# A change to a kernel

A Trainium2 kernel in raw Bass. Each change is traced through the code before it is run; then its result is given, and at the end why.

## The inputs

From the reference program:

~~~python
D_MODEL = 1024
BATCH = 1
SEQ = 512
DEPTH = 1
DEC_BATCH = 8
DEC_SEQ = 1
PAST_LEN = 2048
PAGE_SIZE = 128
N_HEADS = 8
HEAD_DIM = 128
N_KV_HEADS = 2
Q_GROUP = N_HEADS // N_KV_HEADS
ATTN_WIDTH = N_HEADS * HEAD_DIM
IDX_HEADS = 16
IDX_DIM = 64
TOPK_MAX = 256
Q_BLOCK = 128
D_INNER = 2 * D_MODEL
SSM_HEAD_DIM = 64
SSM_HEADS = D_INNER // SSM_HEAD_DIM
SSM_GROUPS = 8
HEADS_PER_GROUP = SSM_HEADS // SSM_GROUPS
D_STATE = 128
CONV_W = 4
CONV_DIM = D_INNER + 2 * SSM_GROUPS * D_STATE
CHUNK = 128
D_FF = -(-(-(-8 * D_MODEL // 3)) // 256) * 256
EPS = 1e-6
SPLIT_SIZES = (ATTN_WIDTH, N_KV_HEADS * HEAD_DIM, N_KV_HEADS * HEAD_DIM,
               IDX_HEADS * IDX_DIM, IDX_DIM, IDX_HEADS,
               D_INNER, CONV_DIM, SSM_HEADS, D_MODEL, D_MODEL)
D_IN_PROJ = (ATTN_WIDTH + 2 * N_KV_HEADS * HEAD_DIM + IDX_HEADS * IDX_DIM + IDX_DIM + IDX_HEADS
             + D_INNER + CONV_DIM + SSM_HEADS + 2 * D_MODEL)
F32 = jnp.float32
~~~

The reference program's inputs, by name, type and shape:

~~~text
x_prompt: float32 [1, 512, 1024]
x_sample: float32 [8, 1, 1024]
cache_k: float32 [1, 160, 128, 2, 128]
cache_v: float32 [1, 160, 128, 2, 128]
cache_idx_k: float32 [1, 160, 128, 64]
state_ssm: float32 [1, 8, 32, 64, 128]
state_conv: float32 [1, 8, 3, 4096]
page_table: int32 [8, 16]
norm1_w: float32 [1, 1024]
w_in: float32 [1, 1024, 10864]
idx_ln_w: float32 [1, 64]
idx_ln_b: float32 [1, 64]
conv_w: float32 [1, 4, 4096]
conv_b: float32 [1, 4096]
dt_bias: float32 [1, 32]
a_log: float32 [1, 32]
d_skip: float32 [1, 32]
ssm_norm_w: float32 [1, 2048]
w_attn_br: float32 [1, 1024, 1024]
w_ssm_br: float32 [1, 2048, 1024]
w_out: float32 [1, 1024, 1024]
norm2_w: float32 [1, 1024]
w_ffn_gate: float32 [1, 1024, 2816]
w_ffn_up: float32 [1, 1024, 2816]
w_ffn_down: float32 [1, 2816, 1024]
normf_w: float32 [1024]
~~~

## The kernel

This version passes the check below. Parts that the changes do not touch are left out, as marked.

~~~python
from contextlib import ExitStack
import concourse.bass as bass
from concourse import mybir
from concourse.alu_op_type import AluOpType as ALU
ACT = mybir.ActivationFunctionType
AX = mybir.AxisListType
# ... lines 7 to 12 stand in the diff
NB = 8
T = SEQ + NB
TH = T // 2
KT = D // P
# ... lines 17 to 19 left out
PAST = 2048
PAGE = 128
NPG = PAST // PAGE
NG = 8
NS = 128
# ... lines 25 to 27 left out
TOPK = 256
TOPK_P = 128
EPS = 1e-6
LOW = -3.0e38
MASK = -1.0e30
OPEN = 1
# ... lines 34 to 41 left out
NK = 1043
# ... lines 43 to 50 left out
def build(nc, x_prompt, x_sample, cache_k, cache_v, cache_idx_k, state_ssm, state_conv, page_table,
# ... lines 52 to 56 left out
    with ExitStack() as ctx:
        def sb(name, shape, dt=F32):
            return ctx.enter_context(nc.sbuf_tensor(name, shape, dt))
        sems = {}
        def S(name):
            if name not in sems:
                sems[name] = ctx.enter_context(nc.semaphore(name))
            return sems[name]
# ... lines 65 to 70 left out
        cst = sb("cst", [P, NK])
# ... lines 72 to 79 left out
        ps = ctx.enter_context(nc.psum_tensor("ps", [P, 8, 512], F32))
        ident, ones = cst[:, K_ID:K_ID + P], cst[:, K_ONE:K_ONE + P]
        blk64, tri, cbias = cst[:, K_BLK:K_BLK + P], cst[:, K_TRI:K_TRI + P], cst[:, K_CB:K_CB + P]
# ... lines 83 to 105 left out
        smp, k1 = W(keep, PAST + 1)
        sel_idx, k1 = W(k1, TOPK)
        small, k1 = W(k1, T)
        dtT = small[0:32, :]
        acT, k1 = W(k1, T)
# ... lines 111 to 132 left out
        drelu, at = W(at, 16)
# ... lines 134 to 137 left out
        dsc, at = W(at, NB * 2 * 8)
# ... lines 139 to 164 left out
        PB = [(4, 0), (4, 128), (4, 256), (5, 0), (5, 128), (5, 256), (6, 0), (6, 128), (6, 256), (6, 384)]
        amx = sb("amx", [P, 4])
        anm = sb("anm", [P, 4])
        asum = sb("asum", [P, 4])
        rt = sb("rt", [P, 5])
# ... lines 170 to 176 stand in the diff
        def R(off, *shape):
# ... lines 178 to 188 left out
        st, sa = W(sa, 2, NB, NS)
        Y, sa = W(sa, 2, T)
        th, sa = W(sa, 2, T)
        thz, sa = W(sa, 2, T)
        sqg, sa = W(sa, 2, T)
# ... lines 194 to 210 left out
        def G(*shape):
            nonlocal so
            n = 1
            for d in shape:
                n *= d
            v = smallg[:, so:so + n]
            so += n
            if len(shape) == 2:
                v = v.rearrange("p (a b) -> p a b", b=shape[1])
            if len(shape) == 3:
                v = v.rearrange("p (a b c) -> p a b c", b=shape[1], c=shape[2])
            return v
        cw = G(24)
        dtg, atg = G(4, 4), G(4, 4)
        sct = G(4, 24)
# ... lines 226 to 233 stand in the diff
        KV, da = W(da, 2, 16, 256)
# ... lines 235 to 240 left out
        pos, da = W(da, 16)
# ... lines 242 to 272 left out
        sq2s[0] = sq2s[1] = [sq2[:, 0, :], sq2[:, 1, :]]
# ... lines 274 to 279 stand in the diff
        GM_SLOTS = [0, 1, 2, 5]
# ... lines 281 to 295 left out
        SUMS_MIX, SUMS_XN, SUMS_HID = 0, 16, 32
# ... lines 297 to 303 stand in the diff
        POS_READ, LROW_READY, DEXP_DONE, PTD_READY = 1, 2, 3, 4
# ... lines 305 to 345 left out
        def load(sp, slot, src, freed=None, col=0):
# ... lines 347 to 386 left out
        def root_norm(act, e, n):
            act.wait_ge(S("norm_summed"), e + 1)
            for rows, cols in ((P, slice(0, 4)), (NB, slice(4, 5))):
                act.activation(rt[0:rows, cols], ps[0:rows, 6, cols], ACT.Sqrt, scale=1.0 / n,
                               bias=eps[0:rows, 0:1]).then_inc(S("norm_root"), 1)
# ... lines 392 to 414 left out
        def rms_dve(v, i, e, w_col):
            recip_norm(v, e)
            v.wait_ge(S("norm_copied"), 2 * e + 2)
            for k in range(KT):
                v.scalar_tensor_tensor(xn[:, k, :], xT[:, k, :], vec[:, w_col + k:w_col + k + 1], rbcs[i],
# ... lines 420 to 426 stand in the diff
            sp.sem_inc(S("sout_out"), OPEN)
            sp.dma_start(cst[:, 0:2 * P], consts[:, 0:2 * P]).then_inc(S("ident_in"), 16)
# ... lines 429 to 435 stand in the diff
                r += n
            sp.dma_start(tapload, conv_w[0].rearrange("i (n p) -> (i n) p", p=P)).then_inc(S("vecs_in"), 16)
            with nc.allow_non_contiguous_dma(reason="a few small vectors"):
                for i, v in enumerate((dt_bias, a_log)):
                    sp.dma_start(hvec[0:32, i:i + 1], v[0].rearrange("(p o) -> p o", o=1)).then_inc(S("vecs_in"), 16)
                for i, v in enumerate((idx_ln_w, idx_ln_b)):
                    for h in range(2):
                        sp.dma_start(ilv[64 * h:64 * h + 64, i:i + 1],
                                     v[0].rearrange("(p o) -> p o", o=1)).then_inc(S("vecs_in"), 16)
                sp.dma_start(dskload[0:2, 0:16], d_skip[0].rearrange("(j k) -> k j", k=2)).then_inc(S("vecs_in"), 16)
# ... lines 446 to 455 left out
                load(sp, 3 + s, w_block(w_in, (3 + s) * 256), N_QKV + 2 * s + 2)
# ... lines 457 to 467 stand in the diff
            sp.wait_ge(S("kvtok_copied"), 5)
# ... lines 469 to 493 left out
            def store_state(g):
                sp.wait_ge(S("state_new"), 2 * g + 2)
                for j in range(2):
                    sp.dma_start(ssm_sample[0].rearrange("b (j h) p n -> (h p) j b n", h=2)[
                        :, bass.ds(2 * g + j, 1)].rearrange("p o b n -> p (o b) n"), st[:, j]).then_inc(S("state_out"), 16)
            def store_conv(g):
                sp.wait_ge(S("ctok_ready"), g + 1)
                for o, c, n in ((0, 256 * g, 256), (256, DI + P * g, P), (384, DI + NG * P + P * g, P)):
                    sp.dma_start(conv_prompt[0, 0][:, bass.ds(c, n)], ctok[0:3, o:o + n]).then_inc(S("ctok_out"), 16)
                    sp.dma_start(conv_sample[0, :, 2, :][:, bass.ds(c, n)], ctok[3:11, o:o + n]).then_inc(S("ctok_out"), 16)
            def store_prompt_state(g):
                sp.wait_ge(S("sout_ready"), g + 1)
                sp.dma_start(ssm_prompt[0, 0].rearrange("h p n -> (h p) n").rearrange("(j q) n -> q j n", q=P)[
                    :, bass.ds(2 * g, 2)], sout).then_inc(S("sout_out"), 16)
            for _ in group_weights(0):
# ... lines 509 to 516 stand in the diff
            load_conv(0)
# ... lines 518 to 520 left out
            def group_io(g, more, last=False):
# ... lines 522 to 529 left out
                if not last:
                    sp.wait_ge(S("state_out"), 32 * g + 32)
# ... lines 532 to 544 left out
            def load_sbr(it, freed):
                load(sp, SBR_SLOTS[it][0], w_block(w_ssm_br, it * 256), freed[0])
                load(sp, SBR_SLOTS[it][1], w_block(w_ssm_br, it * 256, k0=D), freed[1])
# ... lines 548 to 553 stand in the diff
            sp.wait_ge(S("h_done"), 4 * NG)
# ... lines 555 to 560 stand in the diff
            for it in range(4):
# ... lines 562 to 578 left out
            for p in range(1, 4):
                for i, slot in enumerate(DOWN_SLOTS[p % 2]):
                    load_after(sp, Q_DOWN - 1 if p == 1 else Q_DOWN + p - 2, slot,
                               w_block(w_ffn_down, 256 * p, k0=D * i, kt=(8, 8, 6)[i]))
            for b in range(4):
                sp.wait_ge(S("y_ready"), 2 * b + 2)
# ... lines 585 to 591 stand in the diff
            sp.wait_ge(S("sout_out"), 16 * NG + OPEN)
        @block.tensor
        def _(pe):
# ... lines 595 to 609 left out
            def decode_scores(pe):
# ... lines 611 to 646 left out
            pe.sem_inc(S("idx_done"), TILE)
            for name in ("dec_done", "p_turned", "o_done", "logits_done"):
                pe.sem_inc(S(name), OPEN)
            pe.wait_ge(S("ident_in"), 16)
            for b in range(4):
# ... lines 652 to 654 left out
                for k in range(KT):
                    mm = pe.transpose(ps[:, 2 * (b % 2) + k // 4, (k % 4) * P:(k % 4 + 1) * P],
                                      xtok[:, b, k * P:(k + 1) * P], ident)
                mm.then_inc(S("x_turned"), 1)
            pe.wait_ge(S("xs_in"), 16)
            for k in range(KT):
                mm = pe.transpose(ps[:, 5, k * NB:(k + 1) * NB], xstok[0:NB, k * P:(k + 1) * P], ident[0:NB, 0:NB])
# ... lines 662 to 669 stand in the diff
                      stop=True).then_inc(S("tensor_mark"), 1)
# ... lines 671 to 680 left out
            pe.transpose(ps[0:NPG, 6, 0:NB], pgf[0:NB, 0:NPG], ident[0:NB, 0:NB]).then_inc(S("tensor_mark"), 1)
# ... lines 682 to 717 left out
            for b in range(5):
                n, bank = (P, 5 + b % 2) if b < 4 else (NB, 5)
# ... lines 720 to 724 left out
            def group_tile(g, i, k0=0, k1=KT):
                s, j = i // 2, i % 2
                if k0:
                    pass
                elif i == 2:
                    pe.wait_ge(S("bc_in"), 32 * g + 32)
                elif j == 0:
                    pe.wait_ge(w_in_slot[s], 16 * (g + F_SSM[s]) + 16)
                dense(pe, 6 * g + N_SSM + i, j, block_of(s, j), xns, k0=k0, k1=k1)
# ... lines 734 to 741 left out
            def values(i, kv):
                for b in range(4):
                    pe.wait_ge(S("p_ready"), 4 * i + b + 1)
                    for c in range(b + 1):
                        n = AT[b] // P + c
                        bank, col = PB[n]
# ... lines 748 to 777 left out
            def step_aux(g, prev):
# ... lines 779 to 782 left out
                for i in range(4):
                    mm = pe.transpose(ps[0:11, 5, i * P:(i + 1) * P], raw[:, i, SEQ:SEQ + 11], ident)
                mm.then_inc(S("ctok_done"), 1)
                for i in range(4):
                    mm = pe.transpose(ps[:, 4, i * 24:(i + 1) * 24], scl[:, i * P:(i + 1) * P], ident[0:24, 0:24])
                if prev:
# ... lines 789 to 794 stand in the diff
            def step_turn(g, prev):
                pe.wait_ge(S("ctok_ready"), g + 1)
                pe.wait_ge(S("silu_done"), 4 * g + 3)
                for c in range(4):
                    pe.transpose(ps[:, 5, c * P:(c + 1) * P], xc[:, 2, c * P:(c + 1) * P], ident)
# ... lines 800 to 823 left out
            def step_y(g, c):
# ... lines 825 to 835 left out
                                  start=False, stop=True)
# ... lines 837 to 847 stand in the diff
                if prev:
                    spread_norm(pe, g)
                step_turn(g, prev)
                D(2)
                step_decode(g)
# ... lines 853 to 860 stand in the diff
                    D(5, 5, 8)
                step_y(g, 2)
                step_y(g, 3)
                if not more:
# ... lines 865 to 871 stand in the diff
                group(g, True, True)
            group(NG - 1, True, False)
# ... lines 874 to 879 stand in the diff
            def sbr(it, j):
# ... lines 881 to 883 left out
                dense(pe, SBR_TILES[it] + j, j, block_of(slots[0], j) + block_of(slots[1], j),
# ... lines 885 to 895 stand in the diff
            pe.wait_ge(S("norm_copied"), 2 * NG + 2)
            pe.wait_ge(S("decode_read"), POS_READ)
            pe.wait_ge(S("vector_mark"), QK_NEW_READY)
            pe.matmul(ps[0:64, 7, TOPK:TOPK + 1], qk_new.rearrange("p b h -> p (b h)"), ones[:, 0:1],
# ... lines 900 to 985 left out
            def head(q, sums=None):
# ... lines 987 to 1045 left out
        def _(act):
# ... lines 1047 to 1130 left out
            for b in range(5):
                n, bank = (P, 5 + b % 2) if b < 4 else (NB, 5)
                act.wait_ge(S("kv_turned"), b + 1)
                act.activation(kvtok[0:n, b, :], ps[0:n, bank, :], ACT.Copy).then_inc(S("kvtok_copied"), 1)
            with act.Fori(0, NH // 2) as k:
                for i in (2 * k, 2 * k + 1):
                    for b in range(4):
                        act.wait_ge(S("neg_max"), 4 * i + b + 1)
                        l = lg[:, AT[b]:AT[b] + EXT[b]]
                        act.activation(l, l, ACT.Exp, scale=SCALE, bias=anm[:, b:b + 1],
                                       accum_out=asum[:, b:b + 1]).then_inc(S("exp_done"), 1)
# ... lines 1142 to 1150 left out
            def tile_in(g, i):
# ... lines 1152 to 1158 left out
                else:
                    j = i - 4
                    z = ssm_o[:, bass.ds(2 * g + j, 1), :].rearrange("p o (h t) -> p (o h) t", h=2)
                    act.activation(two(thz[:, j, :]), tile_out(j), ACT.Tanh, scale=0.5).then_inc(S("thz_ready"), 1)
                    act.activation(z, tile_out(j), ACT.Copy, scale=0.5).then_inc(S("dense_read"), 1)
            def gate_ahead(i):
                if i < 2:
                    act.wait_ge(S("ctok_done"), NG)
# ... lines 1167 to 1176 stand in the diff
                    act.wait_ge(S("y_done"), 4 * g)
                abc = decays[c % 2]
                for r in range(4):
                    act.activation(M2[:, c % 2, r * P:(r + 1) * P], abc[:, r * P:(r + 1) * P], ACT.Relu, scale=-1.0,
                                   bias=atg[:, c, r:r + 1]).then_inc(S("E_relu"), 1)
                act.activation(Cx2[:, c % 2, :], abc, ACT.Exp).then_inc(S("abc_read"), 1)
                act.wait_ge(S("E_relu"), 16 * g + 4 * c + 4)
                act.activation(M2[:, c % 2, :], M2[:, c % 2, :], ACT.Exp, scale=-1.0).then_inc(S("E_ready"), 1)
                if c < 2 or more:
                    act.wait_ge(S("abc_read"), 4 * g + c + 1)
# ... lines 1187 to 1191 left out
            def group(g, prev, more):
                for i in range(4):
                    act.wait_ge(S("cw_ready"), 3 * g + 3)
                    act.activation(xc[:, i, 0:SEQ], raw[:, i, 0:SEQ], ACT.Identity, scale=cw[:, 5 * i:5 * i + 1],
                                   bias=cw[:, 5 * i + 4:5 * i + 5]).then_inc(S("tap0"), 1)
# ... lines 1197 to 1255 left out
            act.wait_ge(S("sout_out"), 16 * NG - 16 + OPEN)
            act.activation(sout, ps[:, 4, P:3 * P].rearrange("p (j n) -> p j n", n=P), ACT.Copy).then_inc(S("sout_ready"), 1)
            def gate_tile(n, j, free):
# ... lines 1259 to 1261 left out
                act.activation(two(gate[:, j, :]), tile_out(j), ACT.Tanh, scale=0.5).then_inc(S("dense_read"), 1)
            def sbr(it, j):
                act.wait_ge(S("dense_done"), SBR_TILES[it] + 1 + j)
                if it:
# ... lines 1266 to 1276 stand in the diff
            for b in range(NB):
# ... lines 1278 to 1282 left out
            act.wait_ge(S("tensor_mark"), LK_TURNED)
            act.activation(lrow[0:64, :], ps[0:64, 7, 0:TOPK + 1], ACT.Copy).then_inc(S("decode_read"), 1)
            act.wait_ge(S("vector_mark"), DMAX_READY)
            act.activation(lrow[0:64, :], lrow[0:64, :], ACT.Exp, scale=SCALE, bias=dmax,
                           accum_out=dsum).then_inc(S("decode_read"), 1)
# ... lines 1288 to 1325 left out
            for i in range(11):
# ... lines 1327 to 1334 left out
                for j in range(2):
# ... lines 1336 to 1338 left out
                    act.activation(gate[:, j, :], h[j], ACT.Tanh, scale=0.5).then_inc(S("gate_read"), 1)
# ... lines 1340 to 1348 left out
                    act.activation(dst[:, h * 512:(h + 1) * 512], ps[0:n, 2 * (b % 2) + h, :], ACT.Copy).then_inc(S("y_ready"), 1)
# ... lines 1350 to 1356 stand in the diff
            for b in range(5):
                v.wait_ge(S("norm_squared"), b + 1)
                dst, src = (sqsum[:, b * P:(b + 1) * P], sqx[b % 2]) if b < 4 else (sqsum[:, SEQ:T], sqxs)
                v.tensor_reduce(dst, src.rearrange("p k t -> p t k"), AX.X, ALU.add).then_inc(S("squares_added"), 1)
# ... lines 1361 to 1365 left out
            chain = Chain(v, S("dt_steps"))
# ... lines 1367 to 1434 left out
            for b in (1, 2, 3):
                d = sc[:, X0[b] + b * P:X0[b] + (b + 1) * P]
                v.scalar_tensor_tensor(d, cbias, -LOW / -MASK, d, ALU.mult, ALU.add).then_inc(S("sc_ready"), 1)
            v.wait_ge(S("sc_ready"), 3)
# ... lines 1439 to 1445 stand in the diff
                    v.wait_ge(S("dec_done"), OPEN + 2 * k + o + 1)
                    v.wait_ge(S("dsc_ready"), OPEN + 2 * k + o)
                    v.scalar_tensor_tensor(drs.rearrange("p (a h) -> p a h", h=IH),
                                           ps[:, 6 + o, 0:P].rearrange("p (a h) -> p a h", h=IH), 0.0,
                                           wbc[:, bass.ds(k, 1), :].broadcast_to((P, 8, IH)),
                                           ALU.max, ALU.mult).then_inc(S("drs_done"), 1)
                    v.wait_ge(S("drs_done"), OPEN + 2 * k + o + 1)
                    v.tensor_reduce(dsc[:, bass.ds(16 * k + 8 * o, 8)], drs.rearrange("p (a h) -> p a h", h=IH),
                                    AX.X, ALU.add).then_inc(S("dsc_ready"), 1)
            def prompt_round(r):
                for b in (1, 2, 3):
                    v.wait_ge(S("top_cut"), OPEN + 3 * r)
                    v.sem_inc(S("pad"), 1)
# ... lines 1459 to 1461 left out
                    v.sem_inc(S("pad"), 1)
# ... lines 1463 to 1475 left out
            with v.Fori(0, NH) as i:
                for b in range(4):
                    if b == 0:
                        v.wait_ge(S("p_turned"), OPEN + 4 * i)
                    v.wait_ge(S("logits_done"), OPEN + 4 * i + b + 1)
                    v.sem_inc(S("pad"), 1)
                    mask = cbias if b == 0 else sc[:, X0[b]:X0[b] + EXT[b]]
                    v.tensor_tensor_reduce(lg[:, AT[b]:AT[b] + EXT[b]], ps[:, b, 0:EXT[b]], mask, 1.0, LOW,
                                           ALU.add, ALU.max, amx[:, b:b + 1]).then_inc(S("logits_read"), 1)
                    v.wait_ge(S("logits_read"), OPEN + 4 * i + b + 1)
# ... lines 1486 to 1492 left out
            v.wait_ge(S("o_done"), OPEN + NH)
# ... lines 1494 to 1516 stand in the diff
                    v.wait_ge(S("dense_read"), 6 * g + N_SSM + 5 + j)
                    z = ssm_o[:, bass.ds(2 * g + j, 1), :].rearrange("p o t -> p (o t)")
# ... lines 1519 to 1525 left out
            def group(g, prev, more):
                if prev:
                    v.wait_ge(S("abc_read"), 4 * g)
                    v.wait_ge(S("Y_ready"), 2 * g)
# ... lines 1530 to 1535 stand in the diff
                        for i in (2 * pair, 2 * pair + 1):
                            v.wait_ge(S("tap%d" % (t - 1)), 4 * g + i + 1)
                            v.scalar_tensor_tensor(xc[:, i, 0:SEQ], raw[:, i, t:t + SEQ], cw[:, 5 * i + t:5 * i + t + 1],
                                                   xc[:, i, 0:SEQ], ALU.mult,
# ... lines 1540 to 1552 stand in the diff
                for c in range(2):
                    v.tensor_tensor(xdt[:, 2 * c:2 * c + 2, :].rearrange("p c (r q) -> p c r q", q=64),
                                    ps[:, 6 + c, :].rearrange("p (c r q) -> p c r q", r=4, q=64),
                                    dtg[:, 2 * c:2 * c + 2, :].unsqueeze(3).broadcast_to((P, 2, 4, 64)),
                                    ALU.mult).then_inc(S("xdt_ready"), 1)
                v.wait_ge(S("wexp_ready"), g + 1)
                v.wait_ge(S("xdt_ready"), 2 * g + 2)
# ... lines 1560 to 1566 stand in the diff
                v.wait_ge(S("bcast_done"), 2 * g + 1)
                for j in range(2):
# ... lines 1569 to 1575 left out
                    v.tensor_tensor(st[:, j], st[:, j], t2, ALU.add).then_inc(S("state_new"), 1)
                v.wait_ge(S("bcast_done"), 2 * g + 2)
                for j in range(2):
# ... lines 1579 to 1581 left out
                    v.tensor_tensor(t2, ps[:, 4:6, :].rearrange("p k (b n) -> p (k b) n", n=NS), st[:, j],
                                    ALU.mult).then_inc(S("C_used"), 1)
                    v.wait_ge(S("C_used"), 2 * g + j + 1)
                    v.tensor_reduce(ys[:, j, :], t2, AX.X, ALU.add).then_inc(S("ys_ready"), 1)
# ... lines 1586 to 1592 stand in the diff
                    v.wait_ge(S("y_done"), 4 * g + c + 1)
# ... lines 1594 to 1596 left out
                    else:
                        v.tensor_tensor(hT.rearrange("p (r q) -> p r q", q=64), hT.rearrange("p (r q) -> p r q", q=64),
                                        ealast_all[:, bass.ds(4 * g, 4), c:c + 1].broadcast_to((P, 4, 64)),
# ... lines 1600 to 1609 stand in the diff
                    v.wait_ge(S("ys_ready"), 2 * g + j + 1)
                    v.scalar_tensor_tensor(Y[:, j, SEQ:T], xc[:, j, SEQ:T], cw[:, 20 + j:21 + j], ys[:, j, :],
                                           ALU.mult, ALU.add).then_inc(S("Y_sum"), 1)
                for j in range(2):
                    v.wait_ge(S("Y_sum"), 4 * g + 2 * j + 2)
                    v.wait_ge(S("z_ready"), 2 * g + j + 1)
# ... lines 1616 to 1621 stand in the diff
                group(g, True, True)
# ... lines 1623 to 1625 left out
            def gated(it, *js):
                for j in js or (0, 1):
                    v.wait_ge(S("dense_read"), SBR_TILES[it] + 1 + j)
                    m = mix[:, 2 * it + j, :]
# ... lines 1630 to 1636 stand in the diff
                                   ALU.subtract).then_inc(S("dpg_ready"), 1)
            v.wait_ge(S("aux_done"), NG + 1)
            v.tensor_tensor(qk_new.rearrange("p b (g h) -> p g h b", g=2),
                            qkvs[:, 0:8, :].rearrange("p (g h) b -> p g h b", g=2),
                            qkvs[:, 8:10, :].unsqueeze(2).broadcast_to((P, 2, 4, NB)), ALU.mult).then_inc(S("vector_mark"), 1)
            gated(0)
            v.wait_ge(S("decode_read"), POS_READ)
            v.wait_ge(S("dpg_ready"), 2)
            chain(v.tensor_scalar(posc, pos, float(PAST - 1), None, ALU.min))
            v.tensor_scalar(gone, pos, PAST - 0.5, MASK, ALU.is_gt, ALU.mult).then_inc(S("dpg_ready"), 1)
# ... lines 1647 to 1753 left out
            def hidden(i):
# ... lines 1755 to 1757 left out
                for j in range(2):
                    v.wait_ge(S("combined"), 5 * q + MADE_C12 + j)
                    ins = v.scalar_tensor_tensor(hid[:, 2 * i + j, :], hid[:, 2 * i + j, :], 0.5, stages[j], ALU.mult, ALU.mult)
# ... lines 1761 to 1918 left out
~~~

## The check

Each version is built for the chip and then run in the instruction-level simulator with its race detector on. The run must end, and the outputs must be finite and agree with the reference within bounds. A version can fail by a data race, a semaphore race, a deadlock, NaN or inf, wrong values, a read of memory that it has not written, or a refusal by the build. The simulator fills memory that was never written with NaN and refuses most reads of bytes that still belong to an earlier tile. The race detector takes semaphore waits and drains, with what follows from them, as order. Queue order serves between TensorE's matmuls and transposes, except in the row-tile case below; on another engine it does not order a compute instruction's write after an earlier compute instruction's read, whatever the distance. It also counts as data races, when nothing orders them, two engines on one PSUM bank and 32-partition quadrant, reads included; two matmuls from different row tiles of one tiling mode into one bank and quadrant; and two Pool instructions in which different Q7 cores both read or both write the same 16 partitions, the cores being counted from each operand's start partition. A wait on an engine's compute instruction covers its earlier compute instructions. Most reads of SBUF or PSUM bytes last written under another tensor's name are refused, padding included.

## Change 1, to the kernel above

~~~diff
--- before.py
+++ after.py
@@ -7,6 +7,7 @@
 F32 = mybir.dt.float32
 I32 = mybir.dt.int32
 U32 = mybir.dt.uint32
+BF16 = mybir.dt.bfloat16
 P = 128
 D = 1024
 SEQ = 512
@@ -170,7 +171,17 @@
         idxT = sb("idxT", [P, 24], I32)
         gidx = sb("gidx", [P, 16], U32)
         m8 = sb("m8", [P, 3, 8])
-        scratch = nc.dram_tensor("decode_scores", (NB, PAST), F32, kind="Internal").ap()
+        rank_rows = nc.dram_tensor("key_ranks", (NB, PAST), BF16, kind="Internal").ap()
+        sel = sel_idx
+        score = sel[:, 0:136].rearrange("p (b k) -> p b k", k=17)
+        cand, counts, enough = [sel[:, 136 + 24 * i:160 + 24 * i].rearrange("p (j b) -> p j b", b=NB) for i in range(3)]
+        digit, step, found, keep_n, sign = [sel[:, 208 + 8 * i:216 + 8 * i] for i in range(5)]
+        found_i, step_i, cand_i = found.bitcast(I32), step.bitcast(I32), cand.bitcast(I32)
+        above = small[:, 0:204].bitcast(BF16).rearrange("p (j b k) -> p j b k", b=NB, k=17)
+        above_1 = above[:, 0]
+        codes = sb("codes", [P, 16, 3], I32)
+        units_of = sb("units_of", [P, 16])
+        other = sb("other", [P, 2])
         iqslot = [ikt3, ikt1]
         decay_rows = nc.dram_tensor("decay_rows", (4, 32, P), F32, kind="Internal").ap()
         ring_flat = ring[:].rearrange("p s k c -> p (s k c)")[:, 3 * SLOT:]
@@ -226,8 +237,6 @@
         sc0, sc1, sc2, sc3 = G(4, NB), G(4, NB), G(4, NB), G(4, NB)
         xdts, ys = G(2, NB), G(2, NB)
         wexp = G(4, 4)
-        dm8 = G(8)
-        dix = sb("dix", [NB, 8], U32)
         pgb32 = sb("pgb32", [P, P], I32)
         mix, da = W(0, KT, T)
         hid, _ = W(0, FT, T)
@@ -274,6 +283,14 @@
         sqsums = [sqsum, sqsum, gate[:, 0, :]]
         rbcs = [rbc, rbc, gate[:, 1, :]]
         raw_flat = raw.rearrange("p i t -> p (i t)")
+        over, tied, rank = [raw_flat[:, 136 * i:136 * i + 136].rearrange("p (b k) -> p b k", k=17) for i in range(3)]
+        own, first_key, last_new = raw_flat[:, 408:440], raw_flat[:, 440:472], raw_flat[:, 472:480]
+        over_t, tied_t = raw_flat[:, 480:608], raw_flat[:, 608:736]
+        restart, slot_c = raw_flat[:, 736:864], raw_flat[:, 864:866]
+        need, row = raw_flat[:, 866:874], raw_flat[:, 874:938].bitcast(BF16)
+        hits = raw_flat[:, 938:954]
+        ranks = [smp[:, 0:D].bitcast(BF16)] + [st[:, 0].rearrange("p b n -> p (b n)").bitcast(BF16)]
+        marks = th.rearrange("p j t -> p (j t)")[:, 0:D].bitcast(BF16)
         gates_ahead = [raw_flat[:, 2 * T:3 * T], raw_flat[:, 3 * T:4 * T], thz[:, 0, :], thz[:, 1, :],
                        gate[:, 0, :], gate[:, 1, :]]
         SBR_SLOTS = [(0, 1), (3, 4), (0, 1), (3, 4)]
@@ -297,7 +314,7 @@
         DONE_6, DONE_7, DONE_2, DONE_5, DONE_3, DONE_4 = 1, 2, 3, 4, 5, 6
         MADE_U2, MADE_U4, MADE_C22, MADE_C12, MADE_C21 = 1, 2, 3, 4, 5
         VECS_TURNED, IK_MEAN, PAGES_TURNED, IK_VAR, PAGES_SPREAD, TOK_TURNED = 1, 2, 3, 4, 5, 6
-        WBC_DONE, IK_TURNED, POS_TURNED, LK_TURNED, DP_TURNED, DVALUES_DONE = 7, 8, 9, 10, 11, 12
+        WBC_DONE, IK_TURNED, LK_TURNED, DP_TURNED, DVALUES_DONE = 7, 8, 9, 10, 11
         EPS_SET, IQ_ZERO, PAGES_F, DT_ABS, IK_SQ_IN, PAGEST, HEADS_MASKED = 1, 2, 3, 4, 5, 6, 7
         GIDX_READY, IK_READY, IDX_ZERO, WK_READY, MASK_READY, RAW_ZERO = 8, 9, 10, 11, 12, 13
         QK_NEW_READY, ROWS_READY, LK_READY, DMAX_READY, DP_READY, DO_READY = 14, 15, 16, 17, 18, 19
@@ -420,7 +437,7 @@
                                        ALU.mult, ALU.mult).then_inc(S("norm_ready"), 1)
         def load_decays(eng, g, c):
             eng.dma_start(decays[c % 2], decay_rows[c:c + 1, bass.ds(4 * g, 4), :].rearrange("o r l -> (o r l)")
-                          .partition_broadcast(P)).then_inc(S("decays_in%d" % (c % 2)), 16)
+                          .partition_broadcast(P)).then_inc(S("spread_in%d" % (c % 2)), 16)
         block = ctx.enter_context(nc.Block())
         @block.sync
         def _(sp):
@@ -429,7 +446,7 @@
             for b in range(4):
                 sp.dma_start(xtok[:, b, :], x_prompt[0, b * P:(b + 1) * P, :]).then_inc(S("x%d_in" % b), 16)
             sp.dma_start(xstok[0:NB, :], x_sample[:, 0, :]).then_inc(S("xs_in"), 16)
-            sp.dma_start(cst[:, 2 * P:NK], consts[:, 2 * P:NK]).then_inc(S("consts_in"), 16)
+            sp.dma_start(cst[:, 2 * P:NK], consts[:, 2 * P:NK]).then_inc(S("vecs_in"), 16)
             r = 0
             for v, n in ((norm1_w[0], 8), (norm2_w[0], 8), (normf_w, 8), (ssm_norm_w[0], 16), (conv_b[0], 32)):
                 sp.dma_start(vload[r:r + n, :], v.rearrange("(n p) -> n p", p=P)).then_inc(S("vecs_in"), 16)
@@ -457,11 +474,9 @@
             sp.wait_ge(S("ik_steps"), 2)
             sp.dma_start(iqsw[0:64].rearrange("p j b -> p (j b)"), iqs[64:P].rearrange("p j b -> p (j b)")).then_inc(S("iqs_swapped"), 16)
             sp.dma_start(iqsw[64:P].rearrange("p j b -> p (j b)"), iqs[0:64].rearrange("p j b -> p (j b)")).then_inc(S("iqs_swapped"), 16)
-            sp.wait_ge(S("dsc_ready"), OPEN + 16)
-            sp.dma_start(scratch.rearrange("b (o p k) -> p (b o) k", o=2, k=8),
-                         dsc.rearrange("p (a k) -> p a k", k=8)).then_inc(S("dsc_out"), 16)
-            sp.wait_ge(S("dsc_out"), 16)
-            sp.dma_start(smp[0:NB, 0:PAST], scratch).then_inc(S("smp_in"), 16)
+            sp.wait_ge(S("new_score"), 1)
+            with nc.allow_non_contiguous_dma(reason="eight scores"):
+                sp.dma_start(score[0:1, :, 16:17].rearrange("o b k -> o (b k)"), digit[0:NB, 0:1]).then_inc(S("new_score_in"), 16)
             sp.wait_ge(S("iktok_copied"), 2)
             sp.dma_start(ik_prompt[0, 0].rearrange("(b p) d -> p b d", p=P), iktok[:, 0:4, :]).then_inc(S("stored"), 16)
             sp.dma_start(ik_sample[0, :, 0], iktok[0:NB, 4, :]).then_inc(S("stored"), 16)
@@ -509,8 +524,8 @@
                 pass
             sp.wait_ge(S("tensor_mark"), TOK_TURNED)
             sp.dma_start(decay_rows.rearrange("c h l -> h c l"),
-                         acT[0:32, 0:SEQ].rearrange("h (c l) -> h c l", l=P)).then_inc(S("decays_out"), 16)
-            sp.wait_ge(S("decays_out"), 16)
+                         acT[0:32, 0:SEQ].rearrange("h (c l) -> h c l", l=P)).then_inc(S("rows_out"), 16)
+            sp.wait_ge(S("rows_out"), 16)
             for c in range(2):
                 load_decays(sp, 0, c)
             sp.wait_ge(S("o_done"), OPEN + NH)
@@ -548,6 +563,15 @@
             sp.dma_start(pgb32[:], page_table.rearrange("b n -> (b n)").partition_broadcast(P)).then_inc(S("pgb_in"), 16)
             group_io(NG - 1, False, last=True)
             load_sbr(0, (N_SBR + 2, N_SBR + 4))
+            sp.wait_ge(S("state_out"), 32 * NG)
+            sp.wait_ge(S("rank_ready"), 1)
+            sp.dma_start(rank_rows.rearrange("b (o p k) -> p (b o) k", o=2, k=8),
+                         row.rearrange("p (a k) -> p a k", k=8)).then_inc(S("rows_out"), 16)
+            sp.wait_ge(S("rows_out"), 32)
+            def load_ranks(b):
+                sp.dma_start(ranks[b % 2], rank_rows[b].partition_broadcast(P)).then_inc(S("spread_in%d" % (b % 2)), 16)
+            for b in range(2):
+                load_ranks(b)
             store_prompt_state(NG - 1)
             sp.wait_ge(S("sout_out"), 16 * NG + OPEN)
             sp.wait_ge(S("y_done"), 4 * NG)
@@ -555,6 +579,9 @@
             sp.wait_ge(S("ys_ready"), 2 * NG)
             load_sbr(1, (None, None))
             load(sp, GM_SLOTS[3], w_block(w_in, C_GM + 768))
+            for b in range(2, NB):
+                sp.wait_ge(S("ranked"), 2 * (b - 2) + 2)
+                load_ranks(b)
             load_sbr(2, (N_SBR + 8, None))
             load_sbr(3, (N_SBR + 10, None))
             freed = ((N_SBR + 14, None), (None, None), (N_SBR + 16, None), (N_ATT + 2, N_ATT + 4))
@@ -585,7 +612,6 @@
                 sp.dma_start(y_prompt[0, b * P:(b + 1) * P, :], ytok[:, b, :]).then_inc(S("stored"), 16)
             sp.wait_ge(S("y_ready"), 10)
             sp.dma_start(y_sample[:, 0, :], ystok[0:NB, :]).then_inc(S("stored"), 16)
-            sp.wait_ge(S("smp_in"), 16)
             sp.wait_ge(S("stored"), 12 * 16)
             sp.wait_ge(S("ctok_out"), 96 * NG)
             sp.wait_ge(S("state_out"), 32 * NG)
@@ -662,8 +688,7 @@
             mm.then_inc(S("x_turned"), 1)
             pe.wait_ge(S("squares_added"), 5)
             sum_squares(pe, 0, sqsum)
-            pe.wait_ge(S("consts_in"), 16)
-            pe.wait_ge(S("vecs_in"), 16 * 13)
+            pe.wait_ge(S("vecs_in"), 16 * 14)
             pe.transpose(ps[:, 4, 0:72], vload[0:72, :], ident[0:72, 0:72])
             pe.transpose(ps[:, 4, 128:256], tapload, ident)
             pe.matmul(ps[:, 4, 256:272], cst[0:2, K_HALF:K_HALF + P], dskload[0:2, :], start=True,
@@ -789,6 +814,10 @@
                     for j in range(2):
                         mm = pe.transpose(ps[:, 4, P + j * P:P + (j + 1) * P], hT[:, j * P:(j + 1) * P], ident)
                 mm.then_inc(S("aux_done"), 1)
+            def count(i, bank, n):
+                pe.wait_ge(S("counts_ready"), i + 1)
+                pe.matmul(ps[:, bank, 0:n], ones, counts.rearrange("p j b -> p (j b)")[:, 0:n], start=True,
+                          stop=True).then_inc(S("counted"), 1)
             def step_norm(g):
                 pe.wait_ge(S("sqg_added"), g + 1)
                 sum_squares(pe, g + 1, sqg[:, 0, :])
@@ -837,11 +866,17 @@
                 pe.wait_ge(S("xw_ready"), g + 1)
                 pe.matmul(ps[:, 5, 256 * (c % 2):256 * (c % 2) + 256], Bt[:, c, :], xw[:, c, :],
                           start=True, stop=True).then_inc(S("y_done"), 1)
+            def rank_sums():
+                pe.wait_ge(S("counts_ready"), 2 * NG + 2)
+                pe.matmul(ps[:, 4, 0:32], tri, own, start=True, stop=True)
+                pe.matmul(ps[:, 4, 32:64], ones, own, start=True, stop=True)
+                pe.matmul(ps[:, 4, 64:72], ones, last_new, start=True, stop=True).then_inc(S("counted"), 1)
             def group(g, prev, more):
                 D = (lambda *a: group_tile(g + 1, *a)) if more else last_tile
                 D(0, 0, 4)
                 step_aux(g, prev)
                 D(0, 4, 8)
+                count(2 * g + 1, 7, 24)
                 if prev:
                     step_norm(g - 1)
                 D(1)
@@ -853,8 +888,11 @@
                 D(3)
                 step_cb(g)
                 D(4)
+                count(2 * g + 2, 4, 24)
                 step_y(g, 0)
                 D(5, 0, 4)
+                if not more:
+                    rank_sums()
                 step_y(g, 1)
                 D(5, 4, 5)
                 if more:
@@ -865,7 +903,9 @@
                     D(5, 5, 8)
             pe.wait_ge(S("o_read"), OPEN + NH)
             pe.wait_ge(S("vector_mark"), RAW_ZERO)
-            for i in range(2, 6):
+            group_tile(0, 2)
+            count(0, 7, 8)
+            for i in range(3, 6):
                 group_tile(0, i)
             group(0, False, True)
             with pe.Fori(1, NG - 1) as g:
@@ -874,6 +914,7 @@
             step_norm(NG - 1)
             spread_norm(pe, NG)
             pe.wait_ge(S("h_done"), 4 * NG)
+            pe.wait_ge(S("rank_ready"), 1)
             for j in range(2):
                 mm = pe.transpose(ps[:, 4, P + j * P:P + (j + 1) * P], hT[:, j * P:(j + 1) * P], ident)
             mm.then_inc(S("aux_done"), 1)
@@ -885,11 +926,7 @@
                       [ssm_o[:, k, :] for k in range(16)], ready=("ssm_ready", 0) if it + j == 0 else None)
             sbr(0, 0)
             sbr(0, 1)
-            pe.wait_ge(S("dtop_kept"), 4 * NG + OPEN)
             pe.wait_ge(S("sout_ready"), NG)
-            for o in range(2):
-                mm = pe.transpose(ps[:, 4, NB * o:NB * o + NB], sel_idx[0:NB, o * P:(o + 1) * P], ident[0:NB, 0:NB])
-            mm.then_inc(S("tensor_mark"), 1)
             sbr(1, 0)
             sbr(1, 1)
             sbr(2, 0)
@@ -1167,10 +1204,12 @@
                     act.wait_ge(S("dconv_done"), NG)
                 else:
                     act.wait_ge(S("z_ready"), 2 * NG)
+                if i == 4:
+                    act.wait_ge(S("counts_ready"), 2 * NG + 1)
                 act.wait_ge(S("dense_done"), N_SBR + i + 1)
                 act.activation(two(gates_ahead[i]), tile_out(i % 2), ACT.Tanh, scale=0.5).then_inc(S("dense_read"), 1)
             def chunk(g, c, more):
-                act.wait_ge(S("decays_in%d" % (c % 2)), 32 * g + 16 * (c // 2) + 16)
+                act.wait_ge(S("spread_in%d" % (c % 2)), 32 * g + 16 * (c // 2) + 16)
                 if c > 1:
                     act.wait_ge(S("y_done"), 4 * g + c - 1)
                 elif not isinstance(g, int) or g > 0:
@@ -1266,11 +1305,16 @@
                     act.wait_ge(S("mixed"), 2 * it)
                 act.activation(two(mix[:, 2 * it + j, :]), tile_out(j), ACT.Copy, scale=0.5).then_inc(S("dense_read"), 1)
             act.wait_ge(S("ssm_ready"), 2 * NG)
-            act.wait_ge(S("dtop_kept"), 4 * NG + OPEN)
+            def positions(b):
+                act.wait_ge(S("spread_in%d" % (b % 2)), 32 * NG + 16 * (b // 2) + 16)
+                for o in range(2):
+                    act.activation(marks, ranks[b % 2], ACT.Sign, scale=-1.0, bias=slot_c[:, o:o + 1],
+                                   accum_out=hits[:, NB * o + b:NB * o + b + 1]).then_inc(S("ranked"), 1)
+            for b in range(NB):
+                positions(b)
+            act.wait_ge(S("decode_read"), POS_READ)
             sbr(0, 0)
             sbr(0, 1)
-            act.wait_ge(S("tensor_mark"), POS_TURNED)
-            act.activation(pos, ps[:, 4, 0:16], ACT.Copy).then_inc(S("decode_read"), 1)
             sbr(1, 0)
             sbr(1, 1)
             sbr(2, 0)
@@ -1350,7 +1394,7 @@
         @block.vector
         def _(v):
             v.sem_inc(S("idx_added"), HEAD)
-            for name in ("drs_done", "dsc_ready", "top_cut", "logits_read", "dtop_cut", "dtop_kept"):
+            for name in ("drs_done", "dsc_ready", "top_cut", "logits_read"):
                 v.sem_inc(S(name), OPEN)
             v.memset(eps[:], EPS).then_inc(S("vector_mark"), 1)
             v.memset(IQ, 0.0).then_inc(S("vector_mark"), 1)
@@ -1439,7 +1483,13 @@
             v.tensor_copy(wk, sc).then_inc(S("vector_mark"), 1)
             v.wait_ge(S("wbc_ready"), 2)
             chain(v.tensor_tensor(drelu[0:NB, :], drelu[0:NB, :], tok[0:NB, 4, 32:48], ALU.mult))
-            chain(v.tensor_reduce(smp[0:NB, PAST:PAST + 1], drelu[0:NB, :], AX.X, ALU.add))
+            v.memset(score[:, :, 16:17], LOW)
+            v.tensor_reduce(digit[0:NB, 0:1], drelu[0:NB, :], AX.X, ALU.add).then_inc(S("new_score"), 1)
+            for s in range(16):
+                v.memset(units_of[:, s:s + 1], 2.0 ** (30 - 2 * s))
+            chain(v.tensor_scalar(other[:, 0:1], ident[:, 0:1], -LOW, LOW, ALU.mult, ALU.add))
+            for j in range(3):
+                v.tensor_scalar(codes[:, :, j], units_of[:], j + 1.0, 2130706432.0, ALU.mult, ALU.min)
             v.wait_ge(S("vector_mark"), WK_READY)
             def decode_sums(k):
                 for o in range(2):
@@ -1494,23 +1544,77 @@
             v.memset(raw[:, :, 0:3], 0.0).then_inc(S("vector_mark"), 1)
             v.wait_ge(S("vector_mark"), RAW_ZERO)
             v.wait_ge(S("cwg_ready"), 12)
-            def top(g, *pieces):
-                best, row = dm8[0:NB, :], smp[0:NB, :]
-                for piece in pieces:
-                    r = piece // 3
-                    if piece % 3 == 0:
-                        v.wait_ge(S("dtop_cut"), 4 * g + r + OPEN)
-                        v.sem_inc(S("pad"), 1)
-                        v.max(best, row).then_inc(S("dtop_max"), 1)
-                    elif piece % 3 == 1:
-                        v.wait_ge(S("dtop_max"), 4 * g + r + 1)
-                        v.wait_ge(S("dtop_kept"), 4 * g + r + OPEN)
-                        v.sem_inc(S("pad"), 1)
-                        v.max_index(dix[:], best, row).then_inc(S("dtop_index"), 1)
-                    else:
-                        v.match_replace(row, best, row, -3.3e38).then_inc(S("dtop_cut"), 1)
-                        v.wait_ge(S("dtop_index"), 4 * g + r + 1)
-                        v.tensor_copy(sel_idx[0:NB, bass.ds(32 * g + 8 * r, 8)], dix[:]).then_inc(S("dtop_kept"), 1)
+            def chosen(ins, g, n):
+                ins.then_inc(S("digits"), 1)
+                v.wait_ge(S("digits"), 12 * g + n)
+            def sign_search():
+                v.wait_ge(S("new_score_in"), 16)
+                v.wait_ge(S("dsc_ready"), OPEN + 16)
+                chain(v.tensor_copy(score[:, :, 0:16], dsc.rearrange("p (b k) -> p b k", k=16)))
+                chain(v.tensor_scalar(above_1, score, 0.0, None, ALU.is_ge))
+                v.tensor_reduce(counts[:, 0], above_1, AX.X, ALU.add).then_inc(S("counts_ready"), 1)
+            def sign_found():
+                v.wait_ge(S("counted"), 1)
+                chain(v.tensor_scalar(enough[:, 0], ps[:, 7, 0:NB], float(TOPK), None, ALU.is_ge))
+                v.tensor_scalar(sign, enough[:, 0], 2.0, -1.0, ALU.mult, ALU.add)
+                chain(v.tensor_scalar(keep_n, enough[:, 0], float(TOPK - (PAST + 2 - TOPK)), float(PAST + 2 - TOPK), ALU.mult, ALU.add))
+                turn_scores()
+                chain(v.memset(found, 0.0))
+            def turn_scores():
+                chain(v.tensor_tensor(score, score, sign.unsqueeze(2).broadcast_to((P, NB, 17)), ALU.mult))
+                chain(v.tensor_scalar(score[:, :, 16], score[:, :, 16], ident[:, 0:1], other[:, 0:1], ALU.mult, ALU.add))
+            def search(g, h):
+                n = 6 * h
+                chosen(v.tensor_tensor(cand_i, found_i.unsqueeze(1).broadcast_to((P, 3, NB)),
+                                       codes[:, bass.ds(2 * g + h, 1), :].rearrange("p o j -> p (o j)").unsqueeze(2).broadcast_to((P, 3, NB)),
+                                       ALU.bitwise_or), g, n + 1)
+                for j in range(3):
+                    ins = v.tensor_tensor(above[:, j], score, cand[:, j].unsqueeze(2).broadcast_to((P, NB, 17)), ALU.is_ge)
+                chosen(ins, g, n + 2)
+                v.tensor_reduce(counts, above, AX.X, ALU.add).then_inc(S("counts_ready"), 1)
+            def search_found(g, h, bank):
+                n = 6 * h
+                v.wait_ge(S("counted"), 2 * g + h + 2)
+                chosen(v.tensor_tensor(enough, ps[:, bank, 0:24].rearrange("p (j b) -> p j b", b=NB),
+                                       keep_n.unsqueeze(1).broadcast_to((P, 3, NB)), ALU.is_ge), g, n + 3)
+                chosen(v.tensor_reduce(digit, enough.rearrange("p j b -> p b j"), AX.X, ALU.add), g, n + 4)
+                chosen(v.tensor_scalar(step_i, digit, units_of[:, bass.ds(2 * g + h, 1)], None, ALU.mult), g, n + 5)
+                chosen(v.tensor_tensor(found_i, found_i, step_i, ALU.bitwise_or), g, n + 6)
+            def rank_keys():
+                turn_scores()
+                chain(v.tensor_tensor(found, found, sign, ALU.mult))
+                limit = found.unsqueeze(2).broadcast_to((P, NB, 17))
+                v.tensor_tensor(over, score, limit, ALU.is_gt)
+                chain(v.tensor_tensor(tied, score, limit, ALU.is_equal))
+                for i, t in enumerate((over, tied)):
+                    v.tensor_reduce(own[:, 16 * i:16 * i + 16].rearrange("p (b o) -> p b o", o=2),
+                                    t[:, :, 0:16].rearrange("p b (o k) -> p b o k", o=2), AX.X, ALU.add)
+                v.tensor_copy(last_new, over[:, :, 16]).then_inc(S("counts_ready"), 1)
+                chain(v.tensor_reduce(slot_c[:, 0:1], tri, AX.X, ALU.add))
+                v.tensor_scalar(slot_c[:, 1:2], slot_c[:, 0:1], -1.0, P + P + 0.5, ALU.mult, ALU.add)
+                chain(v.tensor_scalar(slot_c[:, 0:1], slot_c[:, 0:1], -1.0, P + 0.5, ALU.mult, ALU.add))
+                r3 = restart.rearrange("p (a k) -> p a k", k=8)
+                chain(v.memset(restart, 1.0))
+                chain(v.memset(r3[:, :, 0:1], 0.0))
+            def rank_found():
+                v.wait_ge(S("counted"), 2 * NG + 2)
+                chain(v.tensor_tensor(first_key, ps[:, 4, 0:32], own, ALU.subtract))
+                odd = first_key.rearrange("p (t b o) -> p t b o", t=2, o=2)[:, :, :, 1]
+                total = ps[:, 4, 32:64].rearrange("p (t b o) -> p t b o", t=2, o=2)
+                chain(v.tensor_tensor(odd, odd, total[:, :, :, 0], ALU.add))
+                chain(v.tensor_reduce(need, total[:, 0], AX.X, ALU.add))
+                chain(v.tensor_tensor(need, need, ps[:, 4, 64:72], ALU.add))
+                chain(v.tensor_scalar(need, need, -1.0, float(TOPK), ALU.mult, ALU.add))
+                for i, (t, c) in enumerate(((over, over_t), (tied, tied_t))):
+                    keys = t[:, :, 0:16].rearrange("p b (o k) -> p b o k", o=2)
+                    head = keys[:, :, :, 0]
+                    chain(v.tensor_tensor(head, head, first_key[:, 16 * i:16 * i + 16].rearrange("p (b o) -> p b o", o=2), ALU.add))
+                    chain(v.tensor_copy(rank[:, :, 0:16], t[:, :, 0:16]))
+                    chain(v.tensor_copy(c.rearrange("p (b k) -> p b k", k=16), rank[:, :, 0:16]))
+                    chain(v.tensor_tensor_scan(c, restart, c, 0.0, ALU.mult, ALU.add))
+                chain(v.tensor_tensor(tied_t.rearrange("p (b k) -> p b k", k=16), tied_t.rearrange("p (b k) -> p b k", k=16),
+                                      need.unsqueeze(2).broadcast_to((P, NB, 16)), ALU.min))
+                v.tensor_tensor(row, tied_t, over_t, ALU.add).then_inc(S("rank_ready"), 1)
             def z_gate(g):
                 for j in range(2):
                     v.wait_ge(S("thz_ready"), 2 * g + j + 1)
@@ -1530,6 +1634,7 @@
                 v.tensor_copy(cw, cwg[:, bass.ds(g, 1), :].rearrange("p o t -> p (o t)")).then_inc(S("cw_ready"), 1)
                 v.tensor_copy(dtg, tok[:, 0:4, bass.ds(4 * g, 4)]).then_inc(S("cw_ready"), 1)
                 v.tensor_copy(atg, actok[:, :, bass.ds(4 * g, 4)]).then_inc(S("cw_ready"), 1)
+                search(g, 0)
                 v.wait_ge(S("cw_ready"), 3 * g + 3)
                 for pair in range(2):
                     for t in range(1, 4):
@@ -1540,13 +1645,13 @@
                                                    ALU.add).then_inc(S("tap%d" % t if t < 3 else "conv_done"), 1)
                 v.tensor_tensor(wexp, alast_all[:, bass.ds(4 * g, 4), :].rearrange("p r c -> p c r"), atg,
                                 ALU.subtract).then_inc(S("wdiff"), 1)
+                search_found(g, 0, 7)
                 if prev:
                     recip_norm(v, g)
                 for i in range(4):
                     v.wait_ge(S("th_ready"), 4 * g + i + 1)
                     v.scalar_tensor_tensor(xc[:, i, :], th[:, i % 2, :], 1.0, xc[:, i, :], ALU.add,
                                            ALU.mult).then_inc(S("silu_done"), 1)
-                top(g, 0)
                 if prev:
                     norm(g - 1)
                 v.wait_ge(S("turned"), g + 1)
@@ -1560,7 +1665,6 @@
                 v.tensor_tensor(xw.rearrange("p c (r q) -> p (c r) q", q=64), xdt.rearrange("p c (r q) -> p (c r) q", q=64),
                                 wexp.rearrange("p c r -> p (c r)").unsqueeze(2).broadcast_to((P, 16, 64)),
                                 ALU.mult).then_inc(S("xw_ready"), 1)
-                top(g, 1, 2)
                 v.wait_ge(S("silu_done"), 4 * g + 4)
                 v.tensor_tensor(xdts, xc[:, 0:2, SEQ:T], dts_all[:, bass.ds(2 * g, 2), :], ALU.mult).then_inc(S("xdts_ready"), 1)
                 v.wait_ge(S("xdts_ready"), g + 1)
@@ -1586,7 +1690,10 @@
                 v.wait_ge(S("cb_done"), g + 1)
                 v.tensor_tensor(CBm, ps[:, 5, :].rearrange("p (c l) -> p c l", l=P),
                                 tri.unsqueeze(1).broadcast_to((P, 4, P)), ALU.mult).then_inc(S("CBm_ready"), 1)
-                top(g, 3, 4, 5, 6, 7, 8)
+                search(g, 1)
+                search_found(g, 1, 4)
+                if not more:
+                    rank_keys()
                 for c in range(4):
                     if c == 3 and more:
                         z_gate(g + 1)
@@ -1600,10 +1707,8 @@
                                         ALU.mult).then_inc(S("h_decayed"), 1)
                         v.wait_ge(S("h_decayed"), 3 * g + c)
                         v.tensor_tensor(hT, hT, inc, ALU.add).then_inc(S("h_done"), 1)
-                    if c == 0:
-                        top(g, 9, 10)
-                    if c == 1:
-                        top(g, 11)
+                    if c == 0 and not more:
+                        rank_found()
                 for j in range(2):
                     v.scalar_tensor_tensor(Y[:, j, 0:SEQ], xc[:, j, 0:SEQ], cw[:, 20 + j:21 + j], ps[:, 6 + j, :],
                                            ALU.mult, ALU.add).then_inc(S("Y_sum"), 1)
@@ -1616,6 +1721,8 @@
                     v.tensor_tensor(Y[:, j, :], Y[:, j, :], ssm_o[:, bass.ds(2 * g + j, 1), :].rearrange("p o t -> p (o t)"),
                                     ALU.mult).then_inc(S("Y_ready"), 1)
             v.wait_ge(S("tok_copied"), 4)
+            sign_search()
+            sign_found()
             z_gate(0)
             group(0, False, True)
             with v.Fori(1, NG - 1) as g:
@@ -1630,7 +1737,8 @@
                     gt = gates_ahead[2 * it + j] if it < 3 else gate[:, j, :]
                     v.scalar_tensor_tensor(m, gt, 1.0, m, ALU.add, ALU.mult).then_inc(S("mixed"), 1)
             v.wait_ge(S("pgb_in"), 16)
-            v.wait_ge(S("dtop_kept"), 4 * NG + OPEN)
+            v.wait_ge(S("ranked"), 2 * NB)
+            v.tensor_scalar(pos, hits, 0.5, PAST / 2.0, ALU.mult, ALU.add).then_inc(S("decode_read"), 1)
             chain(v.tensor_scalar(pgb.rearrange("p b j -> p (b j)"), pgb32[:], float(PAGE), None, ALU.mult))
             v.tensor_copy(dpg[:, :, 0:1], pgb[:, :, 0:1]).then_inc(S("dpg_ready"), 1)
             v.scalar_tensor_tensor(dpg[:, :, 1:NPG], pgb[:, :, 1:NPG], -float(PAGE), pgb[:, :, 0:NPG - 1], ALU.add,
~~~

### Trace

1. The diff in order.
 - `BF16` is added.
 - `scratch` becomes `rank_rows`. Views are cut from `sel_idx` and `small`; `codes`, `units_of` and `other` are new.
 - `dm8` and `dix` go.
 - Views are cut from `raw_flat`, `smp`, `st[:, 0]` and `th`.
 - `POS_TURNED` goes and later marks shift down by one.
 - `decays_in*` becomes `spread_in*`, `consts_in` joins `vecs_in`, and `decays_out` becomes `rows_out`.
 - SP loads the new score, then stores and reloads ranks.
 - PE gains `count` (banks 7 and 4) and `rank_sums` (bank 4), and loses the position transposes.
 - ACT gains `positions` and a `counts_ready` wait.
 - DVE loses `top` and gains a search by sign and digits, `rank_keys` and `rank_found`.

2. `vecs_in`: constants 1, vectors 5, taps 1, `hvec` 2, `ilv` 4 and skip 1 make 14 DMAs, matching `16 * 14`. Every increment is needed, so a partial count cannot pass. The removed mark belonged to the removed transposes, and marks 7 to 11 stay consecutive.

3. Sizes. `score` is 8*17 = 136 words. Three 24-word views reach 208 and five of 8 reach 248, inside 256. `above` is 408 bf16, or 204 words. The `raw_flat` views end at 954, and the first gate starts at 2T = 1040. `row` is 64 words, or 128 bf16. These fit.

4. Counts. `counts_ready` is 1 after `sign_search`, then 2g+2 and 2g+3 per group, so 16 and 17 at g = 7, and 18 after `last_new`. `count(i)` waits i+1: 1, 2, 3, ... 17. `rank_sums` waits 18. `search_found` waits 2g+h+2: 2 and 3 at g = 0, 10 at g = 4 with h = 0, and 16 and 17 at g = 7. `digits` advances by 12 per group. These agree.

5. Can the new PE waits close a cycle? `search(g, 0)` stands before the taps and needs nothing from this group's PE work after `count`. `search(g, 1)` follows `CBm`, whose matmuls precede D(4) on PE. `sign_search` needs the new-score DMA and `dsc_ready`, both from earlier phases. Tiles 3 to 5 of group 0 come after `count(0)`, and `z_gate(0)` comes after `sign_found`. No cycle appears.

6. Bank 7: `count(2g+1)` waits for a DVE instruction after the previous `Y_sum` reads, and DVE reads it before `silu_done`, which `step_turn` waits for. Bank 4: `count(2g+2)` follows the `ys` reads. `rank_sums` waits for 18, after DVE's previous read. The final `hT` transposes wait for `rank_ready`. The printed bank handovers are ordered.

7. Values. At s = 0 the codes are 2^30 and twice 0x7F000000, the last two being out of reach of ordinary scores. With a negative threshold `keep_n` is 2050-256 = 1794, the right rank among 2049 negated scores. Ranks stay at or below 256, exact in bf16. The row sum of `tri` is 128-p, so the slots become p+0.5 and p+128.5. Half of `hits` plus 1024 counts ranks at or below p, or at or below p+128 for the second slot. The arithmetic holds.

8. DVE order inside the new blocks. In `search`, `above` is rewritten only after `counted`, which follows the reduce that read it. `codes` reads `units_of` after the chained `other`, which covers the memsets. `sign` and `keep_n` only read `enough`, and the chained one covers both. These close.

9. `rank_keys` again: `chain(v.tensor_reduce(slot_c[:, 0:1], tri, ...))` writes column 0 and is waited for. Next `v.tensor_scalar(slot_c[:, 1:2], slot_c[:, 0:1], ...)` reads column 0 with no increment and no chain. The very next instruction is `chain(v.tensor_scalar(slot_c[:, 0:1], slot_c[:, 0:1], ...))`, which writes column 0. Does anything stand between the read and the write? The chain's wait comes after its own instruction, so it cannot order that instruction behind the previous one. No `wait_ge` or drain lies between. The check states that queue order outside TensorE does not order a write after an earlier read. The same four bytes per partition are read and then written unordered.

10. Does the old code weaken this? The removed `top` issued `max_index(dix[:], best, row)` and then `match_replace(row, best, row, -3.3e38)` with the `dtop_index` wait only afterwards, also a write behind a read, and that version passes. The Trainium skill's VectorE page has match replace as a two-instruction pair, which may explain the difference; nothing printed proves it. The stated rule still fits the plain `tensor_scalar` pair exactly, with some doubt left.

11. `spread_in0` receives 32 per group, 256 in all. ACT's chunk (7, 2) waits for 32*7+32 = 256. SP issues `load_ranks(0)` on the same semaphore after `rank_ready` and `rows_out`. `rank_ready` comes from DVE at c == 0, needing `y_done` 29 and `rank_sums`, which PE issues before `step_y(g, 1)`. SP's wait for `y_done` 4*NG stands after these loads. On the printed lines nothing shows that the decays of (7, 2) have landed when the rank load may increment. The Trainium skill's DMA page warns that two DMAs in flight on one semaphore can fill each other's count. Parts of `group_io` that could hold another wait are left out. This is a second suspicion, of a semaphore race.

12. ACT's `positions` waits for 272 and upward, which needs all earlier increments. Reload b waits for `ranked` 2(b-2)+2, the second activation on that buffer. `st` is reused after `state_out` 256 and after DVE's reads. These close.

13. Ranking: the `slot_c` write behind an unwaited read is on fully printed lines, holds on every schedule, and executes before `rank_ready`, so it is met before the shared-semaphore hazard. The likely outcome is a data race report; the semaphore race is next, and the old `match_replace` precedent leaves some room for a pass.

Verdict before the run: it fails with a data race (chance of passing: 27 in 100).

### Result

The version failed with a semaphore race.

~~~text
SemaphoreRace: SP (I-349) increments semaphore 130:spread_in0 from 256 to 272 and is not ordered after Activation (I-5232)'s wait for it >= 256, which can be met by Activation (I-5215) (incremented it to 256) and also by this update: on hardware the wait may pass after either.
~~~

## Trying a fix

Step 11: SP's I-349 is `load_ranks(0)`, Activation's I-5232 `chunk(7, 2)`'s wait for 256; `load_ranks(1)` threatens `chunk(7, 3)` alike. Waiting for `abc_read` 32 puts both loads behind both waits. Separately, step 9's `slot_c` overwrite breaks the stated queue rule; its reader is chained.

~~~diff
--- before.py
+++ after.py
@@ -569,4 +569,5 @@
                          row.rearrange("p (a k) -> p a k", k=8)).then_inc(S("rows_out"), 16)
             sp.wait_ge(S("rows_out"), 32)
+            sp.wait_ge(S("abc_read"), 4 * NG)
             def load_ranks(b):
                 sp.dma_start(ranks[b % 2], rank_rows[b].partition_broadcast(P)).then_inc(S("spread_in%d" % (b % 2)), 16)
@@ -1592,5 +1593,5 @@
                 v.tensor_copy(last_new, over[:, :, 16]).then_inc(S("counts_ready"), 1)
                 chain(v.tensor_reduce(slot_c[:, 0:1], tri, AX.X, ALU.add))
-                v.tensor_scalar(slot_c[:, 1:2], slot_c[:, 0:1], -1.0, P + P + 0.5, ALU.mult, ALU.add)
+                chain(v.tensor_scalar(slot_c[:, 1:2], slot_c[:, 0:1], -1.0, P + P + 0.5, ALU.mult, ALU.add))
                 chain(v.tensor_scalar(slot_c[:, 0:1], slot_c[:, 0:1], -1.0, P + 0.5, ALU.mult, ALU.add))
                 r3 = restart.rearrange("p (a k) -> p a k", k=8)
~~~

Each chunk's `Cx2` activation follows its `spread_in` wait and adds one to `abc_read`, so 32 proves that both last waits passed. SP's next step, storing the last prompt state, already needs later work, so no cycle is expected. The extra chain only shifts later counts of `dt_steps`; a left-out fixed wait on it is unlikely. A data race that the first message hid, in the reused `smp`, `th` or `raw` bytes, remains the main risk. Chance of passing: 77 in 100.

The patched version failed with a data race.

~~~text
RaceCondition: Single-core race (core 0)
WRITE(work) without proper synchronization with prior op WRITE(work) which is Activation instruction #640, but this WRITE is only synchronized with Activation instructions through #638.
Prior Instruction I-5268 : ACT Activation wait:S[spread_in0]>=272 out=[dt.bfloat16@work_set+14520:[[32768, 128], [1, 2048]], dt.float32@work_set+938:[[16384, 128], [1, 1]]] in=[dt.bfloat16@work_set+24576:[[32768, 128], [1, 2048]], dt.float32@work_set+864:[[16384, 128], [1, 1]], -1, 0] func=ActivationFunctionType.Sign  update:S[ranked]++1
Current Instruction I-5269 : ACT Activation out=[dt.bfloat16@work_set+14520:[[32768, 128], [1, 2048]], dt.float32@work_set+946:[[16384, 128], [1, 1]]] in=[dt.bfloat16@work_set+24576:[[32768, 128], [1, 2048]], dt.float32@work_set+865:[[16384, 128], [1, 1]], -1, 0] func=ActivationFunctionType.Sign  update:S[ranked]++1
~~~

### A second try, on top of the first

The first fault is gone, and another that it hid now shows. I-5268 and I-5269 are `positions(0)` with `o` at 0 and at 1. Both write the 2048 bf16 elements of `marks` at `work_set+14520`; only the `hits` column differs, 938 against 946. I-5269 carries no wait, and Activation's queue order does not separate the two writes: it is synchronized through #638 only, while I-5268 is #640. The change's `positions` set this off. The same slip recurs at each later call, since the `spread_in` wait covers a load and not the last activation. A repair has to make every activation after the first wait for its predecessor. Activation (b, o) has 2b + o before it, each adding one to `ranked`, so that count serves and no second `marks` buffer is needed.

~~~diff
--- before.py
+++ after.py
@@ -1310,4 +1310,6 @@
                 act.wait_ge(S("spread_in%d" % (b % 2)), 32 * NG + 16 * (b // 2) + 16)
                 for o in range(2):
+                    if 2 * b + o:
+                        act.wait_ge(S("ranked"), 2 * b + o)
                     act.activation(marks, ranks[b % 2], ACT.Sign, scale=-1.0, bias=slot_c[:, o:o + 1],
                                    accum_out=hits[:, NB * o + b:NB * o + b + 1]).then_inc(S("ranked"), 1)
~~~

The waits ask for 1 to 15, each already issued by Activation itself, so they put all 16 writes of `marks` in order and cannot deadlock. Each later increment of `ranked` follows those that SP's waits count, so no semaphore race is added. The first activation wrote `marks` without a report, and `decode_read` keeps `sbr` from `hits` and `slot_c`. What remains is a further fault in later decode code, mostly unprinted, or wrong positions. Chance of passing: 80 in 100.

The patched version passed the check.

The run confirms that the `abc_read` wait, the `slot_c` chain and the `ranked` waits together satisfy the check; the patched version was not run on a chip. The `abc_read` wait cures the semaphore race. The `ranked` waits order the writes of `marks`; as nothing reads `marks`, they quiet the check without changing what the program computes. The `slot_c` chain answers no message and is not proven; its forecast guessed at left-out `dt_steps` waits. "A repair has to make every activation" is too strong: two alternating `marks` buffers need only waits two back.

## Why change 1 failed

An increment outside a wait's count is safe when ordered after that wait, or after the increments it counted; the rank load had neither order. Before the change only decay loads raised this semaphore. A chip could read `decays[0]` stale; that harm was not run.

The second fault rests on the check's order rule: waits and drains count, and queue order serves only TensorE. So two writes of `marks` by Activation need a wait or a drain between them even though nothing reads `marks`.

The trace in hindsight. Step 11 found the pair and its numbers. Step 13 went wrong by ranking it below `slot_c`, "on every schedule", and forecasting a data race.

No run reported step 9's pair, although DVE had executed it before the rank load that drew the first message. The last version chains its reader, but no run shows that the check needs this. Step 10 had noted that the old `max_index` and `match_replace` pair passed with the same shape, then let the rule outweigh it, with some doubt left.

Step 11 left the missing edge tentative, since parts of `group_io` are left out. The message settles that no wait there supplies it.

Step 12 closed `positions` without looking at `marks`, which sixteen activations write; no wait put any of these writes behind the one just before it. The first try's run reported the first pair, and the patched version orders all sixteen.

To carry over. When a semaphore that counts DMA loads is reused for a second set of loads, check that each new load's increment is ordered after the last wait on the old count, or after the increments which that wait counted. For this check, see also that repeated writes of one buffer by one engine other than TensorE are ordered by waits or drains, even where the buffer is never read.
